# Hybrid layer step: sink attention, pooling mixer, gated feed-forward with Winograd products

A Trainium2 kernel in Tile, and a series of changes to it. Each change is traced through the code, then its result is given.

The kernel normalises the input, computes attention with sinks and a pooling branch, projects the result, and runs a gated feed-forward whose large products use a seven-product block scheme. Most of the large float32 products are made of three float32r matmuls on high and low parts; `split` writes the weights' parts with the scalar and vector engines. In the down projection `column_pair` is a generator over four chunks and eight column pairs; it accumulates products in the PSUM banks `ga`, `de` and `al` of a `tri` tile, and the vector engine adds them to `acc4`. Two generators are resumed alternately so that one pair's last product overlaps the next pair's first. Data dependencies are tracked by the framework in code order, and `step` adds by hand that all of an engine's instructions in its body come after up to twelve instructions named in `behind`.

## The inputs

The reference program's inputs, by name, type and shape:

~~~text
x_prompt: float32 [1, 512, 2048]
x_sample: float32 [8, 1, 2048]
cache_k: float32 [1, 8, 128, 4, 64]
cache_v: float32 [1, 8, 128, 4, 64]
state_pool: float32 [1, 8, 15, 1024]
meta_tokens: float32 [16, 2048]
ln_in_g: float32 [2048]
ln_in_b: float32 [2048]
w_in: float32 [1, 2048, 2560]
b_in: float32 [1, 2560]
attn_sinks: float32 [1, 16]
w_pool: float32 [1, 4, 256, 256]
pool_scale: float32 [1, 1024]
w_o: float32 [1, 2048, 2048]
ln1_g: float32 [1, 2048]
ln1_b: float32 [1, 2048]
w_gate: float32 [1, 2048, 5632]
w_up: float32 [1, 2048, 5632]
w_down: float32 [1, 5632, 2048]
ln2_g: float32 [1, 2048]
ln2_b: float32 [1, 2048]
~~~

## The kernel

This version passes the check below. Parts that the changes do not touch are left out, as marked.

~~~python
from contextlib import ExitStack, contextmanager, nullcontext
from itertools import chain
import concourse.bass as bass
import concourse.tile as tile
from concourse import mybir
from concourse._compat import with_exitstack
F32 = mybir.dt.float32
F32R = mybir.dt.float32r
AF = mybir.ActivationFunctionType
ALU = mybir.AluOpType
AX = mybir.AxisListType
P = 128
D = 2048
KT = D // P
SEQ = 512
META = 16
NS = 8
C_ALL = META + NS + SEQ
C_S = META
C_P = META + NS
NTOK = NS + SEQ
HN = NTOK // 2
XN = META + HN
XH = [slice(0, XN), slice(XN, C_ALL)]
HEAD_A = [0, 1, 2, 3, 8, 9, 10, 11]
WIN = 128
POOLH = 15
F_TILES = 44
NPAIR = F_TILES // 2
CH = 11
NCH = F_TILES // CH
ALPHA = 2.0 ** 0.25
EPS = 1e-5
NEG = -1e30
WPRIO = 400
NFILL = 8
NF = 5
NKEEP = 2
LP = 600
WK = 7
WA = 4
NWARM = 52
WB = 5
NRAW = 5
NT = 3
NG = 56
NZ = 16
FRW, RRW, MDW = 18960, 24368, 9880
WIDTH = {"pts": 512, "wh": 512, "wl": 512}
# ... lines 50 to 52 left out
SWAP = [i + 8 if i < 8 else i - 8 if i < 16 else i for i in range(32)]
HALF = [slice(0, HN), slice(HN, NTOK)]
KP = 5
WINO = [range(5), range(6, 11), range(11, 16), range(17, 22)]
PLAIN = {5: ((0, 10), (1, 0)), 16: ((2, 10), (3, 0))}
DHALF = [slice(0, NS + 256), slice(NS + 256, NTOK)]
@with_exitstack
def hybrid_step(ctx, tc, xin, w_in, w_o, w_g, w_u, w_d, w_pool, par_d, cst_d, ident_d, ln2gb, kct_d, vc_d, hist_d,
                ck_d, cv_d, sp_d, yp, ys, nkp, nvp, npp, nks, nvs, nps):
    nc = tc.nc
    PS = bass.MemoryType.PSUM
    sb = ctx.enter_context(tc.tile_pool(name="sb", bufs=1))
    dp = ctx.enter_context(tc.tile_pool(name="dp", bufs=1, space=bass.MemoryType.DRAM))
    class Region:
        def __init__(self, name, dt, w):
            self.t, self.dt, self.spare = sb.tile([P, w], dt, name=name), dt, [(0, w)]
        def take(self, w):
            for j, (a, b) in enumerate(self.spare):
                if b - a >= w:
                    self.spare[j:j + 1] = [(a + w, b)] if b - a > w else []
                    return a
# ... lines 74 to 82 left out
        def __init__(self, *regions):
            self.regions, self.rings = regions, {}
# ... lines 85 to 91 left out
        def tile(self, shape, dt, tag=None, name="", bufs=1, at=None):
            n = 1
            for d in shape[1:]:
                n *= d
            tag = tag or name
            if tag not in self.rings:
                self.ring(tag, max(n, WIDTH.get(tag, 0)), dt, bufs)
            slots, w, i = ring = self.rings[tag]
            assert n <= w and bufs == len(slots), (tag, name, n, w, bufs)
            ring[2] += 1
            reg, a = slots[i % bufs if at is None else at]
            t = reg.t[:shape[0], a:a + n]
            if len(shape) > 2:
                names = "abcd"[:len(shape) - 1]
                t = t.rearrange(f"p ({' '.join(names)}) -> p {' '.join(names)}", **dict(zip(names, shape[1:])))
            return t
        def close(self):
            for slots, w, _ in self.rings.values():
                for reg, a in slots:
                    reg.give(a, w)
# ... lines 112 to 119 left out
    par = cp.tile([P, NPAR], F32, name="par")
    onesd = cp.tile([P, P], F32, name="onesd")
    nc.gpsimd.memset(onesd, 1.0 / D)
    ident = cp.tile([P, P], F32, name="ident")
    h_d = dp.tile([KT, P, NTOK], F32, name="h_d")
    h1_d = dp.tile([KT, P, NTOK], F32, name="h1_d")
    a_d = dp.tile([2 * len(PLAIN), P, NTOK], F32, name="a_d")
    t_d = dp.tile([NPAIR, 7, P, 2, HN], F32, name="t_d")
    def row_tile(name, w=NTOK):
        return ap_.tile([P, NTOK], F32, tag="row", name=name, bufs=bufs["row"])[:, :w]
    behind = {}
    @contextmanager
    def step(*engines):
        block = nc.cur_bb.bb
        last = block.instructions[-1]
        yield
        code = block.instructions
        start = next(k for k in reversed(range(len(code))) if code[k] is last) + 1
        new = {}
        for i in code[start:]:
            if i.engine in [e.engine for e in engines]:
                new.setdefault(i.engine, []).append(i)
                for j in behind.get(i.engine, ()):
                    tc.add_manual_dep(i, j, mybir.DependencyInfo(mybir.DependencyClass.NoSync,
                                                                 mybir.DependencyReason.DATA), reason="step")
        behind.update({e: [i.name for i in v][-12:] for e, v in new.items()})
    def load_raw(src, name):
        raw = wp.tile([P, 1024], F32, tag="raw", name=f"raw_{name}", bufs=bufs["raw"])[:, :src.shape[-1]]
        with tc.high_priority(prio[0]):
            nc.sync.dma_start(raw, src)
        return raw
    def split(s, name, lo=None):
        wh, wl = [sp[0].tile(list(s.shape), F32R, tag=t, bufs=sp[1]) for t in ("wh", "wl")]
        with tc.high_priority(prio[0]):
            nc.scalar.copy(wh, s)
            last_lo[0] = (lo or nc.vector).tensor_sub(wl, s, wh.bitcast(F32)).ins
        return wh, wl
    last_lo = [None]
    def weight_sum(op, *args):
        with tc.high_priority(prio[0]):
            i = op(*args).ins
        tc.add_manual_dep(i, last_lo[0].name, mybir.DependencyInfo(mybir.DependencyClass.NoSync,
                                                                   mybir.DependencyReason.DATA), reason="sum")
    def products(out, wh, wl, hi, lo, first, last, onto=False):
        for j, o in enumerate(out):
            nc.tensor.matmul(o, wh, hi[j], start=first, stop=False, skip_group_check=onto)
            nc.tensor.matmul(o, wh, lo[j], start=False, stop=False, skip_group_check=onto)
        for j, o in enumerate(out):
            nc.tensor.matmul(o, wl, hi[j], start=False, stop=last, skip_group_check=onto)
    def full_block(src, name, out, hi, lo, low=None, apart=False, side=None, between=None):
        def mm(w, g, js):
            for kk in range(4):
# ... lines 172 to 190 left out
    def rstd_of(pool, var, n, name):
        w = var.shape[-1]
        if w < HN:
            ve, r, t = [pool.tile([P, NS], F32, tag=f"rs{i}", name=f"rs{i}_{name}", bufs=3)[:n, :w] for i in range(3)]
        else:
            ve, r, t = [pool.tile([P, HN], F32, tag="r" if i == 1 else "t", bufs=1 if i == 1 else NT) for i in range(3)]
# ... lines 197 to 204 left out
    def stats_tile(pool, name):
        return (pool.tile([P, 4, 6], F32, tag="ln_st", name=f"st_{name}", bufs=3),
                pool.tile([P, 2], F32, tag="ln_mv", name=f"mv_{name}", bufs=3))
    def stats_end(pool, st, mv, n, name):
        nc.vector.bn_aggr(mv[:n], st[:n].rearrange("p a b -> p (a b)"))
        return mv[:n, 0:1], rstd_of(pool, mv[:n, 1:2], n, name)
    mixf = {}
    with ExitStack() as sa:
        act, pa, px = Pool(rr), Pool(mid, fr, rr), Pool(mid)
        ps = sa.enter_context(tc.tile_pool(name="psA", bufs=4, space=PS))
        def mm_tile(name):
            return ps.tile([P, 512], F32, tag="mm", name=name, bufs=2)
        def aux_tile(shape, tag, name, bufs):
            return ps.tile(shape, F32, tag=tag, name=name, bufs=bufs)
        def zt_tile(name, n=C_ALL):
            return pa.tile([P, 2 * XN], F32, tag="zt", name=name, bufs=4)[:, :n]
        spans = [(0, P), (P, P), (XN, P), (XN + P, P)]
        xt = [[row_tile(f"x{i}_{c}", 512) for c in range(4)] for i in range(4)]
        xe = px.tile([P, D], F32, name="xe")
        warm = pa.tile([P, 1], F32, name="warm")
        def load_x(i, eng=nc.sync):
            r0, n = spans[i]
            for c in range(4):
                eng.dma_start(xt[i][c], xin[r0:r0 + n, c * 512:(c + 1) * 512])
        kvr, kvw = {}, {}
        def load_kvw(g, eng=nc.sync):
            for i2 in range(2):
                kvr[g, i2] = raw = wp.tile([P, 1024], F32, tag="raw", bufs=NRAW)
                eng.dma_start(raw.rearrange("p (b c) -> p b c", b=2),
                              w_in[2 * i2:2 * i2 + 2, :, g * 512:(g + 1) * 512].rearrange("b p c -> p b c"))
# ... lines 235 to 246 left out
        mv = [pa.tile([P, 3, 2], F32, name=f"mv{h}") for h in range(2)]
        nc.gpsimd.memset(mv[0], 0.0)
        def stats(i):
            st = pa.tile([P, 4, 6], F32, tag="ln_st", name=f"st{i}", bufs=3)
# ... lines 251 to 256 left out
        def stats_e():
            t = pa.tile([P, 2, 2, 256], F32, tag="s", name="sq_e", bufs=2).rearrange("p a b c -> p (a b c)")[:64]
            ac = pa.tile([P, 2, 2], F32, name="ac")[:64]
            nm = pa.tile([P, 1], F32, name="nm_e")[:64]
# ... lines 261 to 270 left out
        def normalisers(h):
            n = 3 - h
            r = rstd_of(pa, mv[h][:, :n, 1], P, f"x{h}")
            nmr = pa.tile([P, 3], F32, name=f"nmr{h}")[:, :n]
# ... lines 275 to 283 left out
        xhi = [act.tile([P, KT, xw[h]], F32R, name=f"xhi{h}") for h in range(2)]
        xlo = [act.tile([P, KT, xw[h]], F32R, name=f"xlo{h}") for h in range(2)]
        last, tps, norm = [], {}, {}
        def x_norm(h, c):
            for i in range(2):
                norm[h](xt[2 * h + i][c], i, nc.scalar)
            if h == 0:
                norm[h](xe[:64, c * 512:(c + 1) * 512], 2, nc.vector)
# ... lines 292 to 299 left out
        def x_split(h, k2):
# ... lines 301 to 313 left out
            last.append(nc.sync.dma_start(h_d[ks, :, HALF[h]].rearrange("k p c -> p k c"), y).ins)
        def in_block(i, name, c0=0, apart=False, side=None):
            halves, cs = (0, 1), (slice(c0, xw[0]), slice(0, xw[1]))
            out = [mm_tile(f"mm_{name}_{h}")[:, cs[h]] for h in halves]
            full_block(w_in[i], name, out, lambda k: [xhi[h][:, k, cs[h]] for h in halves],
                       lambda k: [xlo[h][:, k, cs[h]] for h in halves], apart=apart, side=side)
            return out
# ... lines 321 to 327 left out
        kT = pa.tile([P, 2, C_ALL], F32, name="kT")
        vtm = pa.tile([P, 5, 256], F32, name="vtm")
        vsT = pa.tile([P, 2, NS], F32, name="vsT")
        zkv = [pa.tile([P, C_ALL], F32, tag=("u", "q")[i // 2], name=f"zkv{i}", bufs=2 + i // 2) for i in range(4)]
        def kv_weights(g, blocks):
            kvw.setdefault(g, []).extend(split(kvr[g, i // 2][:, i % 2 * 512:i % 2 * 512 + 512], f"kv{g}{i}")
                                         for i in blocks)
        def kv_mm(h, k2):
            for k in (2 * k2, 2 * k2 + 1):
                sl = slice(k % 4 * P, (k % 4 + 1) * P)
                for i in range(4):
                    wh, wl = kvw[k // 4][i]
                    products([out[i]], wh[:, sl], wl[:, sl], [xhi[h][:, k, :]], [xlo[h][:, k, :]], k == 0, k == KT - 1)
        def kv_banks(h):
            return [mm_tile(f"kv{i}_{h}")[:, :xw[h]] for i in range(2)] + \
                   [aux_tile([P, 512], "sc", f"kv{i}_{h}", 4)[:, :xw[h]] for i in (2, 3)]
        three = (nc.tensor, nc.vector, nc.scalar)
        with step(*three):
# ... lines 346 to 362 left out
        for h in range(2):
            for g in range(4):
                n = h * 4 + g + 1
                with step(*three):
                    x_split(h, 2 * g + 1)
                    if n < 8 and n != 4:
                        x_norm(n // 4, n % 4)
                with step(*three):
# ... lines 371 to 401 left out
        cst = pa.tile([P, NCST], F32, name="cst")
# ... lines 403 to 408 left out
        ko = pa.tile([P, 256], F32, tag="pts", name="ko", bufs=4)
        kvs = pa.tile([P, 2, 256], F32, tag="pts", name="kvs", bufs=4)[:NS]
# ... lines 411 to 419 left out
        for i in range(2):
# ... lines 421 to 427 left out
            tq = aux_tile([P, 512], "o", f"tqv{i}", 1)
            nc.tensor.transpose(tq[:META, 0:P], z[:, 0:META], ident)
            nc.tensor.transpose(tq[:NS, P:2 * P], z[:, C_S:C_P], ident)
            nc.scalar.copy(vtm[:META, 4, fs], tq[:META, 0:P])
            nc.scalar.copy(kvs[:, 1, fs], tq[:NS, P:2 * P])
        nc.sync.dma_start(nkp, ko)
# ... lines 434 to 440 left out
        qd = pa.tile([P, 2, 8, NS], F32, name="qd")
        nc.gpsimd.memset(qd, 0.0)
        def q_block(t):
            out = in_block(4 + t, f"q{t}", META)
            z = zt_tile(f"zq{t}")
            for h, o in enumerate(out):
                nc.vector.tensor_scalar(z[:, (slice(META, XN), XH[1])[h]], o, par[:, PBIAS + 4 + t:PBIAS + 5 + t], 0.125,
                                        op0=ALU.add, op1=ALU.mult)
            q = pa.tile([P, C_ALL], F32, tag="q", name=f"q{t}", bufs=3)
            rope(z, q, f"q{t}", META)
            for j in range(2):
                h = slice(64 * j, 64 * j + 64)
# ... lines 453 to 465 left out
        def att_softmax(t, sc):
            soft[t] = []
            sink = [par[:, PSINK + HEAD_A[t] + 4 * j:PSINK + HEAD_A[t] + 4 * j + 1] for j in range(2)]
            for bh in range(2):
                s = pa.tile([P, 2, 2, 256], F32, tag="s", name=f"s{t}_{bh}", bufs=2)
                st = pa.tile([P, 4, 2, 2], F32, tag="sst", name=f"sst{t}_{bh}", bufs=2)
                mx, nm, den, es = st[:, 0], st[:, 1], st[:, 2], st[:, 3]
                for bb in range(2):
                    n = NB0 if bh == 0 and bb == 0 else 256
                    mask = cst[:, CM0:CM0 + NB0] if n == NB0 else cst[:, CM1:CM1 + 256]
                    for j in range(2):
# ... lines 477 to 481 left out
                for bb in range(2):
                    n = NB0 if bh == 0 and bb == 0 else 256
                    for j in range(2):
                        nc.scalar.activation(s[:, bb, j, :n], s[:, bb, j, :n], AF.Exp, bias=nm[:, j, bb:bb + 1],
# ... lines 486 to 490 left out
                for bb in range(2):
                    n = NB0 if bh == 0 and bb == 0 else 256
                    for j in range(2):
                        nc.vector.tensor_scalar(s[:, bb, j, :n], s[:, bb, j, :n], den[:, j, bb:bb + 1], None,
                                                op0=ALU.mult)
                soft[t].append(s)
        def att_turn(t):
            pts[t] = []
            for b in range(4):
                s, bb = soft[t][b // 2], b % 2
                tp = aux_tile([P, 2, 2, P], "sc", f"tp{t}_{b}", 4)
                pt = pa.tile([P, 2, 2, P], F32, tag="pts", name=f"pts{t}_{b}", bufs=4)
                if b == 0:
                    for j in range(2):
                        nc.tensor.transpose(tp[:META, 0, j, :], s[:, 0, j, 0:META], ident)
                        nc.tensor.transpose(tp[:, 1, j, :], s[:, 0, j, C_P:C_P + P], ident)
                    nc.scalar.copy(pt[:META, 0], tp[:META, 0])
                    nc.scalar.copy(pt[:, 1], tp[:, 1])
                else:
                    for j in range(2):
                        for c in range(2):
                            nc.tensor.transpose(tp[:, c, j, :], s[:, bb, j, c * P:(c + 1) * P], ident)
                    nc.scalar.copy(pt, tp)
                pts[t].append(pt)
        def att_values(t):
            mixf[t] = row_tile(f"mixf{t}")
            o = aux_tile([P, 4, P], "o", f"o{t}", 1)
            for b in range(4):
                for j in range(2):
                    kv = 2 * (t // 4) + j
                    for c, (vch, kn) in enumerate([(4, META), (0, P)] if b == 0 else [(b - 1, P), (b, P)]):
                        nc.tensor.matmul(o[64 * j:64 * j + 64, b, :], vtm[:kn, vch, kv * 64:kv * 64 + 64],
                                         pts[t][b][:kn, c, j, :], start=(c == 0), stop=(c == 1))
            nc.vector.tensor_copy(mixf[t][:, NS:NTOK], o.rearrange("p a b -> p (a b)"))
        def u_block(ub, apart=False, side=None):
            w = 2 << (ub // 2)
            hist = pa.tile([P, NS, POOLH], F32, tag="hist", name=f"hist{ub}", bufs=2)
            with tc.issue_after(last[-1]):
                nc.sync.dma_start(hist, hist_d[ub])
            out = in_block(12 + ub, f"u{ub}", apart=apart, side=side)
            u = pa.tile([P, C_ALL], F32, tag="u", name=f"u{ub}", bufs=2)
            bias = par[:, PBIAS + 12 + ub:PBIAS + 13 + ub]
            cur = [u] + [zt_tile(f"ws{ub}_{i}") for i in range(ub // 2 + 1)]
            if apart:
                d = pa.tile([P, NTOK], F32, name=f"d{ub}")
            else:
                d = zt_tile(f"d{ub}")
            dh = pa.tile([P, NTOK], F32R, tag="dh", name=f"dh{ub}", bufs=3)
            dl = pa.tile([P, NTOK], F32R, tag="dl", name=f"dl{ub}", bufs=3)
            dd[ub] = dh, dl
            for h, (c0, c1) in enumerate(((C_P, XN), (XN, C_ALL)) if apart else ((C_P, C_ALL),)):
                if h == 0:
                    nc.vector.tensor_scalar(u[:, NS:C_P], out[0][:, 0:META], bias, None, op0=ALU.add)
                    nc.vector.tensor_scalar(u[:, 0:NS], out[0][:, C_S:C_P], bias, None, op0=ALU.add)
                    nc.vector.tensor_scalar(u[:, C_P:XN], out[0][:, C_P:XN], bias, None, op0=ALU.add)
                if c1 == C_ALL:
                    nc.vector.tensor_scalar(u[:, XN:C_ALL], out[1], bias, None, op0=ALU.add)
                for i in range(1, len(cur)):
                    sh = 2 ** (i - 1)
                    a = c0 if h else NS + 2 ** i - 1
                    nc.vector.tensor_add(cur[i][:, a:c1], cur[i - 1][:, a:c1], cur[i - 1][:, a - sh:c1 - sh])
                nc.vector.scalar_tensor_tensor(d[:, c0 - META:c1 - META], cur[-1][:, c0:c1], 1.0 / w, u[:, c0:c1],
                                               op0=ALU.mult, op1=ALU.subtract)
                if h == 0:
                    hs = pa.tile([P, NS], F32, tag="hs", name=f"hs{ub}", bufs=2)
                    nc.vector.tensor_reduce(out=hs, in_=hist[:, :, POOLH + 1 - w:POOLH], op=ALU.add, axis=AX.X)
                    nc.vector.tensor_add(hs, hs, u[:, 0:NS])
                    nc.vector.scalar_tensor_tensor(d[:, 0:NS], hs, 1.0 / w, u[:, 0:NS], op0=ALU.mult, op1=ALU.subtract)
                ds = slice(c0 - META if h else 0, c1 - META)
                nc.scalar.copy(dh[:, ds], d[:, ds])
                nc.vector.tensor_sub(dl[:, ds], d[:, ds], dh[:, ds].bitcast(F32))
# ... lines 562 to 567 left out
            uo = pa.tile([P, 2, P], F32, tag="uo", name=f"uo{ub}", bufs=1)
# ... lines 569 to 574 left out
        dd = {}
        def pool_group(g, apart=False):
            raw = load_raw(w_pool[:, g * 512:(g + 1) * 512], f"pool{g}")
            wph, wpl = split(raw, f"pool{g}")
            kbs = [8 + 2 * g + m for m in range(2)]
            for kb in kbs:
                mixf[kb] = row_tile(f"mixf{kb}")
            for hs in ((0,), (1,)) if apart else ((0, 1),):
                for m, kb in enumerate(kbs):
                    out = [mm_tile(f"pm{g}_{m}_{h}")[:, :HN] for h in hs]
                    for k in range(2):
# ... lines 586 to 591 left out
        def sample_attention():
# ... lines 593 to 602 left out
            sT = pa.tile([P, 2, 64], F32, tag="smT", name="sT")
            nc.scalar.copy(sT.rearrange("p j n -> p (j n)"), st_.rearrange("p j t b -> p (j t b)"))
            prod = pa.tile([P, 8, NS], F32, tag="smp", name="prod")
            nc.vector.tensor_add(prod, qd[:, 0], qd[:, 1])
            for i in range(2):
                ts = slice(4 * i, 4 * i + 4)
                nc.vector.tensor_mul(prod[:, ts, :], prod[:, ts, :], kT[:, i:i + 1, C_S:C_P].to_broadcast([P, 4, NS]))
            yield
            sp = aux_tile([P, 512], "pt", "smp", 1)
            for j in range(2):
                nc.tensor.transpose(sp[:64, j * P:(j + 1) * P], sT[:, j, :], ident)
            nc.tensor.matmul(sp[:64, 256:258], prod.rearrange("p t b -> p (t b)"), cst[:, CIND:CIND + 2],
                             start=True, stop=True)
            sm = pa.tile([64, 2, 130], F32, tag="sm", name="sm")
# ... lines 617 to 619 left out
            m = pa.tile([64, 2], F32, tag="smm", name="smm")
            nc.vector.reduce_max(out=m, in_=sm, axis=AX.X)
            nc.vector.tensor_scalar(m, m, -1.0, None, op0=ALU.mult)
            den = pa.tile([64, 2], F32, tag="smd", name="smd")
# ... lines 624 to 628 left out
            ss = pa.tile([64, 2, 64], F32, tag="sms", name="sms")
# ... lines 630 to 635 left out
            pT = pa.tile([P, 3, 8, NS], F32, tag="spT", name="spT")
# ... lines 637 to 641 left out
            for b in range(NS):
                vc = vcs[b // 4][:, b % 4]
                for t4 in range(2):
                    for j in range(2):
                        kv = 2 * t4 + j
                        nc.tensor.matmul(so[64 * j:64 * j + 64, 4 * t4:4 * t4 + 4, b], vc[:, kv * 64:kv * 64 + 64],
                                         pT[:, j, 4 * t4:4 * t4 + 4, b], start=True, stop=True)
            sv = pa.tile([P, 8, NS], F32, tag="sv", name="sv")
# ... lines 650 to 670 left out
        for t in range(8):
# ... lines 672 to 678 left out
            done, us = us, []
            names = order[t].split()
            block(names[0])
            if t == 6:
# ... lines 683 to 713 left out
    ps, banks = scope.enter_context(tc.tile_pool(name="psB", bufs=8, space=PS)), 8
    def bank(name, w=HN):
        return ps.tile([P, 512], F32, tag="bank", name=name, bufs=banks)[:, :w]
    def slot(name, shape=(2, HN), at=None):
        return gp.tile([P, *shape], F32R, tag="g", name=name, bufs=NG, at=at)
# ... lines 719 to 728 left out
    def pair(d, k2, h):
        return d[2 * k2:2 * k2 + 2, :, HALF[h]].rearrange("k p c -> p k c")
    def t_tile(name):
        return pb.tile([P, 2, HN], F32, tag="t", name=name, bufs=NT)
    def fill_tile(name, at):
        return pb.tile([P, 2, HN], F32, tag="fill", name=name, bufs=NF, at=at)
# ... lines 735 to 755 left out
    def out_proj(h, side=None):
        zs = pb.tile([P, HN], F32, tag="zs", bufs=2)
# ... lines 758 to 790 left out
    def put(name, i, s):
        hi, lo = bop[name][i]
        nc.scalar.copy(hi, s)
        nc.vector.tensor_sub(lo, s, hi.bitcast(F32))
    def ln1(h, zs):
        mp = bank(f"mean{h}")
        nc.tensor.matmul(mp, onesd, zs, start=True, stop=True)
        mean = pb.tile([P, HN], F32, tag="zs", bufs=2)
# ... lines 799 to 823 left out
        else:
            def centre(k2):
                a = z1[1][k2]
                nc.vector.tensor_sub(a, a, both(mean))
# ... lines 828 to 830 left out
            r = pb.tile([P, HN], F32, tag="r", bufs=1)
# ... lines 832 to 883 left out
    class Set:
        def __init__(self, w, i, name):
            self.w, self.i, self.name = w, i, name
            self.raw, self.bk, self.p1, self.s3, self.next, self.made = {}, {}, None, False, None, {}
        def q(self, r, c):
            if (r, c) not in self.raw:
                self.raw[r, c] = load_raw(self.w[self.i + (NPAIR if r else 0), :, c * 1024:(c + 1) * 1024],
                                          f"{self.name}_{r}{c}")
            return self.raw[r, c]
        def s(self, t, a, b, op):
            weight_sum(op, self.q(*t), self.q(*a), self.q(*b))
            return self.q(*t)
        def early(self):
            self.s((1, 0), (0, 0), (1, 0), nc.vector.tensor_sub)
            self.s3 = True
        def source(self, n):
            if n not in self.made:
                self.made[n] = {
# ... lines 902 to 906 left out
            return self.made[n]
        def prod(self, n, bk, first=True, halves=(0, 1)):
            b = {1: "b11", 2: "b21", 3: "b22", 4: "t4", 5: "t1", 6: "t2", 7: "t3"}[n]
            src = self.source(n)
            for g in halves:
                wh, wl = split(src[:, g * 512:(g + 1) * 512], f"{self.name}_{n}{g}")
                if g == 0 and n == 1:
                    self.early()
                if g == 0 and n == 3 and self.next and (self.next.p1 is not None or self.next.bk):
                    self.next.early()
                for kk in range(4):
                    k = 4 * g + kk
                    sl = slice(kk * P, (kk + 1) * P)
                    hi, lo = bop[b][k // 2]
                    products([bk], wh[:, sl], wl[:, sl], [hi[:, k % 2, :]], [lo[:, k % 2, :]], k == 0 and first, k == 7, True)
# ... lines 922 to 995 left out
        def out(j):
            if j == 0:
                nc.vector.tensor_mul(go[0][:, HALF[0]], go[0][:, HALF[0]], c11)
            else:
                nc.vector.tensor_mul(go[1], go[1], uo[1])
# ... lines 1001 to 1007 left out
    def staged(go, i):
# ... lines 1009 to 1023 left out
        for n, y in ((1, go[1]), (3, t12), (5, t34)):
            hi, lo = [t_tile(f"{x}{n}_{i}").rearrange("p a c -> p (a c)") for x in ("sh", "sl")]
            nc.scalar.copy(hi.bitcast(F32R), y)
            nc.vector.tensor_sub(lo.bitcast(F32R), y, hi)
            for j, y in enumerate((hi, lo)):
                nc.sync.dma_start(t_d[i, n:n + 2, :, j, :].rearrange("n p c -> p n c"),
                                  y.rearrange("p (n c) -> p n c", n=2))
# ... lines 1031 to 1042 left out
    fills = [s.ahead(n) for n in (1, 2) for s in sets[:NKEEP]]
    for j, s in enumerate(sets[NKEEP + 1::2][:NFILL]):
        if j % 2 == 0:
            f = fill_tile(f"fill{j}", (2 + j // 2) % NF)
        fills.append(s.ahead(1, f[:, j % 2, :]))
    pe = nc.tensor
    for f in (fills[0], g1, fills[0]):
        with step(pe):
            next(f)
    for j, f in enumerate(fills[1:]):
        with tc.high_priority(LP if j < 9 else 0):
            next(g1, None)
# ... lines 1055 to 1060 left out
    order = [rows[0][(rows[2] + i) % 16] for i in range(16)]
    end = sorted(a for _, a in order)[-2:]
    assert end[1] == end[0] + NTOK
    nxt = raws[2] % NRAW
    raws[0] = raws[0][nxt:] + raws[0][:nxt] + [(fr, end[0])]
    raws[2] = 0
    rows[0] = sorted((x for x in order if x[1] not in end), key=lambda x: x[1])
    rows[2] = -(6 * NPAIR + 2 * (NPAIR - len(PLAIN))) % 14
    bufs.update(raw=NRAW + 1, row=14)
    side = ()
    for j, i in enumerate(turn):
        go = gate_out(sets[2 * j], i, side or ())
        side = up_out(sets[2 * j + 1], go, i)
    scope.close()
    scope = ExitStack()
    ps, banks = scope.enter_context(tc.tile_pool(name="psC", bufs=8, space=PS)), 2
    raws[0].pop()
    fr.give(end[0], 2 * NTOK)
    for p in (wp, ap_, pb, sp[0]):
        p.close()
# ... lines 1081 to 1087 left out
    rp.rings["wd"] = [[(fr, x) for x in up + [fr.take(1280) for _ in range(4)]], 1280, 0]
    acc4, af, ah, al_, made = [], [], [], [], {}
    free = [*range(32, 40), *range(48, 56), *range(8), *range(40, 48), *range(8, 32)]
    ORDER = (1, 7, 2, 6, 4, 5, 3)
    sync = nc.sync
    ops, wd, given = [{n: [] for n in ORDER} for _ in range(NCH)], {}, [0]
    def load_ops(c, k):
        for n in ORDER:
            while k and len(ops[c][n]) < KP:
                i = WINO[c][len(ops[c][n])]
                t = slot(f"op{c}_{n}_{i}", at=free[given[0] % NG])
                given[0] += 1
# ... lines 1100 to 1103 left out
    def load_w(c, j):
        if c == NCH:
            return
        with step(sync):
            for r in range(2):
                raw = rp.tile([P, 2 * KP * P], F32, tag="wd", name=f"wd{c}_{j}_{r}", bufs=8)
                o = P * (c % 2)
                nc.sync.dma_start(raw, w_d[c, j + 8 * r, :, o:o + 2 * KP * P])
                v = raw.rearrange("p (k b c) -> p b k c", k=KP, b=2)
                wd[c, j, r, 0], wd[c, j, r, 1] = v[:, 0], v[:, 1]
            if c == 0:
                acc4.append(accp.tile([P, 4, HN], F32, tag="acc", name=f"acc{j}", bufs=8))
                for r in range(2):
                    nc.sync.dma_start(acc4[j][:, 2 * r:2 * r + 2, :].rearrange("p a c -> p (a c)"), h1_d[j + 8 - 8 * r])
# ... lines 1118 to 1120 left out
    def load_plain(q):
        if q < 4:
            pl[q] = plp.tile([P, 4, 4, P], F32, tag="pl", name=f"pl{q}", bufs=3)
            for f, (c, x) in enumerate(places):
                nc.sync.dma_start(pl[q][:, f], w_d[c, 4 * q:4 * q + 4, :, x * P:(x + 1) * P].rearrange("m p c -> p m c"))
    def split_plain(q):
        for f in range(4):
            with step(nc.scalar, nc.vector):
                ws[q, f] = split(pl[q][:, f].rearrange("p m c -> p (m c)"), f"dp{q}_{f}")
    def plain_first():
        nonlocal pb, zp, plp
        rp.close()
        plp = Pool(fr)
        at = [up[0], up[0] + 2048, 0]
        plp.rings["pl"] = [[(fr, x) for x in at], 2048, 0]
        for x in at:
            fr.spare = [z for y in fr.spare for z in ((y[0], min(y[1], x)), (max(y[0], x + 2048), y[1])) if z[0] < z[1]]
        pb.close()
        pb, zp = Pool(fr), Pool(Region("mid_c", F32, MDW))
        sp[0].close()
        keep = gp.rings["g"][0][8:16]
        for reg, x in gp.rings["g"][0]:
            if (reg, x) not in keep and reg is rr:
                reg.give(x, 2 * HN)
        sp[:] = [Pool(rr), KT]
        WIDTH.update(wh=512, wl=512)
        def fits(x):
            return any(a <= x and x + 512 <= b for a, b in rr.spare)
        order = [x for a, b in rr.spare[::-1] for x in range(a, b, 512) if fits(x)]
        early = [x for x in order if x >= keep[-1][1]]
        order = early + [x for x in order if x < keep[0][1] and x >= 5120] + [x for x in order if x < 5120]
        order = order[:2 * KT]
        for i, t in enumerate(("wh", "wl")):
            sp[0].rings[t] = [[(rr, x) for x in order[i::2]], 512, 0]
        for x in order:
            rr.spare = [z for y in rr.spare for z in ((y[0], min(y[1], x)), (max(y[0], x + 512), y[1])) if z[0] < z[1]]
        for q in range(3):
            with step(sync):
                load_plain(q)
        split_plain(0)
    def column_pair(c, j):
        A = {(r, b): wd[c, j, r, b] for r in range(2) for b in range(2)}
        tri = ps.tile([P, 3, 512], F32, tag="tri", name=f"tri{c}_{j}", bufs=2)[:, :, :HN]
        ga, de, al = [tri[:, i, :] for i in range(3)]
        ac = acc4[j]
        if c == 0:
            for r in range(2):
                h = ac[:, 2 * r:2 * r + 2, :]
                nc.scalar.activation(h, h, AF.Copy, scale=ALPHA)
        def products_of(n, bk, src, first):
            if (c, j, n) in made:
                wh, wl = made.pop((c, j, n))
            else:
                with step(nc.scalar, nc.vector) if c == NCH - 1 and (n == 2 or j == 7) else nullcontext():
                    wh, wl = split(src(), f"d{c}_{j}_{n}")
            for k in range(KP):
                hi, lo = ops[c][n][k][:, 0, :], ops[c][n][k][:, 1, :]
                products([bk], wh[:, k, :], wl[:, k, :], [hi], [lo], k == 0 and first, k == KP - 1, True)
        def add(t, a, b, op):
            weight_sum(op, A[t], A[a], A[b])
            return A[t]
        source = {1: lambda: A[0, 0], 7: lambda: add((1, 0), (0, 0), (1, 0), nc.vector.tensor_sub), 2: lambda: A[0, 1],
                  6: lambda: add((1, 0), (1, 1), (1, 0), nc.vector.tensor_sub), 4: lambda: A[1, 1],
                  5: lambda: add((0, 0), (1, 0), (0, 0), nc.vector.tensor_add),
                  3: lambda: add((0, 1), (0, 1), (1, 0), nc.vector.tensor_sub)}
        def prod(n, bk, first=True):
            products_of(n, bk, source[n], first)
        def gather(a, b):
            nc.vector.tensor_add(a, a, b)
        if c == NCH - 1 and j == 7:
            raw = {}
            def sums(*ns):
                for n in ns:
                    with step(nc.scalar, nc.vector):
                        raw[n] = source[n]()
            def early(*ns):
                for n in ns:
                    with step(nc.scalar, nc.vector):
                        made[c, j, n] = split(raw[n], f"d{c}_{j}_{n}")
            def collect(a, b):
                with step(nc.vector):
                    gather(a, b)
            both = lambda x: x.rearrange("p (o c) -> p o c", o=1).to_broadcast([P, 2, HN])
            x, y = [ps.tile([P, 512], F32, tag=f"end{i}", name=f"end{i}", bufs=1)[:, :HN] for i in range(2)]
            with step(nc.tensor):
                prod(1, al)
            yield
            with step(nc.tensor):
                prod(7, ga)
            sums(2, 4)
            early(2)
            sums(6, 5)
            early(6)
            sums(3)
            yield
            with step(nc.tensor):
                prod(2, de)
            collect(ac[:, 1:3, :], tri[:, 0::2, :])
            early(4)
            yield
            with step(nc.tensor):
                prod(6, al, False)
            early(5, 3)
            yield
            with step(nc.tensor):
                prod(4, ga, False)
            yield
            with step(nc.tensor):
                prod(5, x)
            yield
            with step(nc.tensor):
                prod(3, y)
            plain_first()
            collect(ac[:, 0:2, :], both(al))
            collect(ac[:, 0, :], ga)
            collect(ac[:, 2:4, :], tri[:, 1:3, :])
            collect(ac[:, 1::2, :], both(x))
            collect(ac[:, 3, :], y)
            yield
            return
        prod(1, al)
        yield
        prod(7, ga)
        gather(ac[:, 1:3, :], tri[:, 0::2, :])
        yield
        prod(2, de)
        yield
        prod(6, al, False)
        gather(ac[:, 0, :], al)
        yield
        prod(4, ga, False)
        yield
        prod(5, al, False)
        gather(ac[:, 0:2, :], tri[:, 0::2, :])
        yield
        if c == NCH - 1 and j == 6:
            made[c, j, 3] = split(source[3](), f"d{c}_{j}_3")
            yield
        prod(3, al, False)
        gather(ac[:, 2:4, :], tri[:, 1:3, :])
        yield
    load_w(0, 0)
    load_ops(0, 10)
    load_w(0, 1)
    load_ops(0, 25)
    load_w(0, 2)
    load_w(0, 3)
    pairs = [(c, j) for c in range(NCH) for j in range(8)]
    g, before = [column_pair(0, j) for j in range(2)]
    for i in range(6):
        next(g)
        next(before)
    next(g)
    load_w(0, 4)
    for x, (c, j) in enumerate(pairs[2:], 2):
        g = column_pair(c, j)
        end = x + 1 == len(pairs)
        next(g)
        if end:
            next(before)
            next(g)
        with step(nc.tensor) if end else nullcontext():
            next(before)
        if x + 3 < len(pairs):
            load_w(*pairs[x + 3])
        for i in range(end, 5):
            next(g)
            if c + 1 < NCH:
                if j < 7 and i == 0:
                    load_ops(c + 1, 3 if c else 5 if j == 6 else 4)
                elif j == 7:
                    load_ops(c + 1, (4, 0, 5, 0, 5)[i])
            elif j <= 2 * len(PLAIN):
                if j and i == 1:
                    f, t = j - 1, af[j - 1]
                    ah.append(slot(f"ah{f}", (NTOK,), 8 + 2 * f))
                    al_.append(slot(f"al{f}", (NTOK,), 9 + 2 * f))
                    with step(nc.scalar, nc.vector):
                        nc.scalar.copy(ah[f], t)
                        nc.vector.tensor_sub(al_[f], t, ah[f].bitcast(F32))
                if j < 2 * len(PLAIN) and i == 0:
                    af.append(slot(f"af{j}", (NTOK,), 16 + j).bitcast(F32))
                    with step(sync):
                        nc.sync.dma_start(af[j], a_d[j])
        before = g
    next(before)
    acc = [acc4[m % 8][:, 2 - 2 * (m // 8):4 - 2 * (m // 8), :].rearrange("p a c -> p (a c)") for m in range(KT)]
    scope.close()
    ps, banks = ctx.enter_context(tc.tile_pool(name="psD", bufs=8, space=PS)), 8
    def down_first(q, between=None):
        hs = DHALF[0]
        out = [bank(f"d{4 * q + i}", hs.stop) for i in range(4)]
        if q < 3:
            split_plain(q + 1)
        for f in range(4):
            wh, wl = ws[q, f]
            if f == 2 and between:
                between()
            with step(nc.tensor):
# ... lines 1320 to 1326 left out
    gb = [[(zp if i and q else pb).tile([P, 512], F32, name=f"gb{i}_{q}") for q in range(4)] for i in range(2)]
    pe, dve, act_ = nc.tensor, nc.vector, nc.scalar
    epsc = pb.tile([P, 1], F32, name="epsc")
    nc.gpsimd.memset(epsc, EPS)
    small = lambda w, name: pb.tile([P, w], F32, name=name)
    class Rows:
# ... lines 1333 to 1348 left out
        def out(self, q, tp, hs=slice(0, 512), n=0):
            if hs.start == 0:
                self.z.append(zp.tile([P, 512], F32, tag="z", name=f"z{self.k}_{q}", bufs=NZ))
# ... lines 1352 to 1360 left out
        def part(self, q):
            with step(pe):
                tp = self.turn(q, slice(0, 512), False)
            self.out(q, tp)
        def onto(self, q, between=None):
            for n, hs in enumerate([slice(0, 256), slice(256, 512)] if (self.k, q) == (3, 3) else [slice(0, 512)]):
                for f in range(4):
                    with step(pe):
                        if f == 0:
                            tp = self.turn(q, hs, True)
                        products([tp], ah[f][:, self.cs], al_[f][:, self.cs], [ws[q, f][0][:, hs]], [ws[q, f][1][:, hs]],
                                 False, f == 3, True)
                    if f == 0 and between:
                        between()
                self.out(q, tp, hs, n)
        def aggregate(self):
            with step(dve):
                nc.vector.bn_aggr(self.mv, self.st.rearrange("p a b -> p (a b)"))
        def mean(self):
            with step(act_):
                nc.scalar.activation(junk[:, 0:4], self.sum, AF.Identity, scale=-1.0 / D, accum_out=self.mu)
        def square(self, q):
            with step(act_):
                nc.scalar.activation(junk, self.z[q], AF.Square, bias=self.mu, accum_out=self.sq[:, q:q + 1])
        def variance(self):
            with step(act_):
                nc.scalar.activation(junk[:, 0:4], self.sq, AF.Identity, scale=1.0 / D, accum_out=self.var)
# ... lines 1388 to 1399 left out
        def centre(self, q):
            with step(dve):
                nc.vector.scalar_tensor_tensor(self.z[q], self.z[q], self.mu, gb[0][q], op0=self.op, op1=ALU.mult)
# ... lines 1403 to 1411 left out
    class Sample:
        def __init__(self):
# ... lines 1414 to 1419 left out
            self.z, self.sq = [pb.tile([P, KT, NS], F32, name=n) for n in ("zs", "zq")]
            self.gc = pb.tile([P, 2, KT, 1], F32, name="gc")
# ... lines 1422 to 1429 left out
        def gather(self, js):
            for j in js:
                with step(act_):
                    nc.scalar.copy(self.z[:, j::8, :], acc4[j][:, 0::2, 0:NS])
# ... lines 1434 to 1447 left out
        def close(self):
            v = self.total(self.sq, "zv")
            ve, t, self.r = [small(NS, f"{n}_s") for n in ("ve", "t", "r")]
            with step(dve):
                nc.vector.tensor_scalar(ve, v, EPS, None, op0=ALU.add)
            with step(act_):
                nc.scalar.activation(t, ve, AF.Sqrt)
            yield
            r = self.r
            with step(dve):
                nc.vector.reciprocal(r, t)
                nc.vector.tensor_mul(t, r, r)
                nc.vector.tensor_mul(t, t, ve)
                nc.vector.tensor_scalar(t, t, -0.5, 1.5, op0=ALU.mult, op1=ALU.add)
                nc.vector.tensor_mul(r, r, t)
            yield
            with step(dve):
                z, gc = self.z, self.gc
                nc.vector.tensor_mul(z, z, self.wide(r))
                nc.vector.tensor_mul(z, z, gc[:, 0].to_broadcast([P, KT, NS]))
                nc.vector.tensor_add(z, z, gc[:, 1].to_broadcast([P, KT, NS]))
            yield
        def end(self):
            with step(pe):
                to = bank("to", P)
# ... lines 1473 to 1555 left out
    for q in range(2):
# ... lines 1557 to 1560 left out
        y = zp.tile([P, 512], F32, tag="z", name=f"y{q}", bufs=NZ)
# ... lines 1562 to 1572 left out
    def blocks(w):
        k, m = w.shape
        return np.ascontiguousarray(w.reshape(k // P, P, m // P, P).transpose(2, 1, 0, 3)).reshape(m // P, P, k)
# ... lines 1576 to 1626 left out
_OUTS = [(512, 2048), (8, 2048), (128, 256), (128, 256), (15, 1024), (8, 128, 256), (8, 128, 256), (8, 15, 1024)]
_SHAPES = [(1, 512, 2048), (8, 1, 2048), (1, 1, 128, 4, 64), (1, 1, 128, 4, 64), (1, 1, 15, 1024),
           (1, 8, 128, 4, 64), (1, 8, 128, 4, 64), (1, 8, 15, 1024)]
def kernel(**inputs):
# ... lines 1631 to 1635 left out
    for name, a in _layout({k: _np.asarray(v) for k, v in inputs.items()}).items():
        a = _np.ascontiguousarray(a)
        arrays[f"in_{name}_dram"] = a
        args.append(nc.dram_tensor(f"in_{name}_dram", a.shape, mybir.dt.from_np(a.dtype), kind="ExternalInput").ap())
    for i, shape in enumerate(_OUTS):
        args.append(nc.dram_tensor(f"out_{i}_dram", shape, F32, kind="ExternalOutput").ap())
# ... lines 1642 to 1646 left out
~~~

## The check

Each version is built for the chip and then run in the instruction-level simulator with its race detector on. The run must end, and the outputs must be finite and agree with the reference within bounds. A version can fail by a data race (a PSUM bank conflict among them), a semaphore race, a deadlock, NaN or inf, wrong values, a read of memory that it has not written, or a refusal by the build. The simulator fills memory that was never written with NaN and refuses most reads of bytes that still belong to an earlier tile. Tile gives a tile its slot at its first write; tiles of one tag take their slots in the order in which the code first writes them, while other ready work may be reordered; a deadlock over slots is found when the kernel is built.

## Change 1, to the kernel above

~~~diff
--- before.py
+++ after.py
@@ -1253,9 +1253,6 @@
         prod(5, al, False)
         gather(ac[:, 0:2, :], tri[:, 0::2, :])
         yield
-        if c == NCH - 1 and j == 6:
-            made[c, j, 3] = split(source[3](), f"d{c}_{j}_3")
-            yield
         prod(3, al, False)
         gather(ac[:, 2:4, :], tri[:, 1:3, :])
         yield
@@ -1274,16 +1271,11 @@
     load_w(0, 4)
     for x, (c, j) in enumerate(pairs[2:], 2):
         g = column_pair(c, j)
-        end = x + 1 == len(pairs)
         next(g)
-        if end:
-            next(before)
-            next(g)
-        with step(nc.tensor) if end else nullcontext():
-            next(before)
+        next(before)
         if x + 3 < len(pairs):
             load_w(*pairs[x + 3])
-        for i in range(end, 5):
+        for i in range(5):
             next(g)
             if c + 1 < NCH:
                 if j < 7 and i == 0:
@@ -1303,7 +1295,8 @@
                     with step(sync):
                         nc.sync.dma_start(af[j], a_d[j])
         before = g
-    next(before)
+    with step(nc.tensor):
+        next(before)
     acc = [acc4[m % 8][:, 2 - 2 * (m // 8):4 - 2 * (m // 8), :].rearrange("p a c -> p (a c)") for m in range(KT)]
     scope.close()
     ps, banks = ctx.enter_context(tc.tile_pool(name="psD", bufs=8, space=PS)), 8
~~~

The change drops the early split of product 3 for `j == 6` in the last chunk, resumes the last pair like the others, and wraps the final `next(before)` in `step(nc.tensor)`. Two things are to be checked: whether the `behind` names tied to the matmuls of `prod(3, y)` all belong to earlier instructions, and whether every `column_pair` generator is still resumed through its last product.

`step` reads `behind` only once its body has run: `for j in behind.get(i.engine, ())` stands below `yield`. The last resumption of pair (3, 7) contains `with step(nc.tensor):` around `prod(3, y)`. `products` issues three matmuls per `k`, so with `KP = 5` that inner step covers fifteen, and at its exit the tensor entry of `behind` becomes the fourth to the fifteenth of them. The outer step then closes over the same fifteen and ties each one to those twelve names.

So the first matmul of product 3 waits for the fifteenth. The fifteenth accumulates in bank `y` after the first, which carries the start flag, and is besides tied to itself. The circle is closed: none of the fifteen can be scheduled, nor `collect(ac[:, 3, :], y)`, which reads their bank.

The resumptions are in order. Pair (3, 7) gets one, five from `range(5)` and the final one, seven for seven products; the `j == 6` pair gets six and one. The nested step alone deadlocks the build.

Verdict: it deadlocks.

Result: the version deadlocked.

~~~text
DeadlockException: cap-gate deadlock; caps={fr_sb_56: 1, rr_sb_56: 1, mid_a_sb_56: 1, o_psA_69: 1, sc_psA_69: 4, pt_psA_69: 1, mm_psA_69: 2, mid_b_sb_56: 1, bank_psB_3872: 8, tri_psC_15807: 2, end0_psC_15807: 1, end1_psC_15807: 1, mid_c_sb_56: 1, bank_psD_20180: 8}: Deadlock detected!
  line 1635, in kernel: with tile.TileContext(nc, schedule_with_timeline_sim=True, auto_bufs=True) as tc:
~~~

## Change 2, to the kernel above

~~~diff
--- before.py
+++ after.py
@@ -1213,23 +1213,18 @@
             early(6)
             sums(3)
             yield
-            with step(nc.tensor):
-                prod(2, de)
+            prod(2, de)
             collect(ac[:, 1:3, :], tri[:, 0::2, :])
             early(4)
             yield
-            with step(nc.tensor):
-                prod(6, al, False)
+            prod(6, al, False)
             early(5, 3)
             yield
-            with step(nc.tensor):
-                prod(4, ga, False)
-            yield
-            with step(nc.tensor):
-                prod(5, x)
-            yield
-            with step(nc.tensor):
-                prod(3, y)
+            prod(4, ga, False)
+            yield
+            prod(5, x)
+            yield
+            prod(3, y)
             plain_first()
             collect(ac[:, 0:2, :], both(al))
             collect(ac[:, 0, :], ga)
@@ -1253,9 +1248,6 @@
         prod(5, al, False)
         gather(ac[:, 0:2, :], tri[:, 0::2, :])
         yield
-        if c == NCH - 1 and j == 6:
-            made[c, j, 3] = split(source[3](), f"d{c}_{j}_3")
-            yield
         prod(3, al, False)
         gather(ac[:, 2:4, :], tri[:, 1:3, :])
         yield
@@ -1274,16 +1266,11 @@
     load_w(0, 4)
     for x, (c, j) in enumerate(pairs[2:], 2):
         g = column_pair(c, j)
-        end = x + 1 == len(pairs)
         next(g)
-        if end:
-            next(before)
-            next(g)
-        with step(nc.tensor) if end else nullcontext():
-            next(before)
+        next(before)
         if x + 3 < len(pairs):
             load_w(*pairs[x + 3])
-        for i in range(end, 5):
+        for i in range(5):
             next(g)
             if c + 1 < NCH:
                 if j < 7 and i == 0:
@@ -1303,7 +1290,8 @@
                     with step(sync):
                         nc.sync.dma_start(af[j], a_d[j])
         before = g
-    next(before)
+    with step(nc.tensor):
+        next(before)
     acc = [acc4[m % 8][:, 2 - 2 * (m // 8):4 - 2 * (m // 8), :].rearrange("p a c -> p (a c)") for m in range(KT)]
     scope.close()
     ps, banks = ctx.enter_context(tc.tile_pool(name="psD", bufs=8, space=PS)), 8
~~~

The change removes `step(nc.tensor)` from the last pair's products 2, 6, 4, 5 and 3, drops the `j == 6` early split and the special resumption, and wraps the final `next(before)` in `step(nc.tensor)`. Two things are to be checked: whether the `behind` names used by that final step all belong to earlier instructions, and whether tracked dependencies alone keep the unwrapped products correct in `al` and `ga`.

The seventh resumption of pair (3, 7) issues `prod(3, y)` bare, then `plain_first()` and five `collect` calls. The steps entered inside it are `step(sync)`, `step(nc.scalar, nc.vector)` and `step(nc.vector)`, and `step` files names by `i.engine`, so the tensor entry is untouched. When the outer step closes, that entry holds the last twelve of the fifteen matmuls of `prod(7, ga)`, emitted in the second resumption. The step's edges point product 3 back to them only. The resumptions are 1 + 5 + 1 = 7 for this pair and 6 + 1 = 7 for `j == 6`.

`ga`, `de` and `al` are rows of `[P, 3, 512]`, one bank each. Products 1 and 7 start `al` and `ga`; the first `collect` reads `tri[:, 0::2, :]`, those two banks; products 6 and 4 follow in code with `first` False, so they add. Read-after-write holds the `collect` behind products 1 and 7, and write-after-read holds 6 and 4 behind the `collect`. `al` then contains 1 + 6 and `ga` 7 + 4. `de`, `x` and `y` are each started once in a bank of their own.

Verdict: it passes the check.

Result: the version passed the check.

## Change 3, on top of change 2

~~~diff
--- before.py
+++ after.py
@@ -1202,11 +1202,9 @@
                     gather(a, b)
             both = lambda x: x.rearrange("p (o c) -> p o c", o=1).to_broadcast([P, 2, HN])
             x, y = [ps.tile([P, 512], F32, tag=f"end{i}", name=f"end{i}", bufs=1)[:, :HN] for i in range(2)]
-            with step(nc.tensor):
-                prod(1, al)
-            yield
-            with step(nc.tensor):
-                prod(7, ga)
+            prod(1, al)
+            yield
+            prod(7, ga)
             sums(2, 4)
             early(2)
             sums(6, 5)
~~~

The change also takes `step(nc.tensor)` off `prod(1, al)` and `prod(7, ga)`, so only the final `next(before)` orders the last pair's matmuls by hand. Two things are to be checked: whether `al` and `ga` are started, read by `collect` and accumulated onto in that order without the steps, and whether the older `behind` entry for the tensor engine leaves the final step an acyclic order.

`prod(1, al)` is emitted in the last pair's first resumption, `prod(7, ga)` in its second, the `collect` of `tri[:, 0::2, :]` in its third, `prod(6, al, False)` in its fourth and `prod(4, ga, False)` in its fifth. The start flag is `k == 0 and first`, so `al` and `ga` are started once each. The `collect` reads what products 1 and 7 wrote, and products 6 and 4 write what the `collect` read. Both relations are tracked on the `tri` tile in code order, so start, read and accumulation keep their sequence with no step.

`behind.update` runs when a step closes and takes names from `code`, instructions already emitted. The tensor entry met by the final step was therefore written by a step that closed earlier; the steps inside the final resumption are for `sync`, scalar and vector. The fifteen matmuls of `prod(3, y)` get edges back to those names. Tracked edges also point back in code, and `tri` has two slots, with pair (3, 5) finished before pair (3, 7) begins. The earliest unscheduled instruction is always free to go, so the order is acyclic.

Verdict: it passes the check.

Result: the version passed the check.

## Change 4, to the kernel above

~~~diff
--- before.py
+++ after.py
@@ -516,9 +516,9 @@
             mixf[t] = row_tile(f"mixf{t}")
             o = aux_tile([P, 4, P], "o", f"o{t}", 1)
             for b in range(4):
-                for j in range(2):
-                    kv = 2 * (t // 4) + j
-                    for c, (vch, kn) in enumerate([(4, META), (0, P)] if b == 0 else [(b - 1, P), (b, P)]):
+                for c, (vch, kn) in enumerate([(4, META), (0, P)] if b == 0 else [(b - 1, P), (b, P)]):
+                    for j in range(2):
+                        kv = 2 * (t // 4) + j
                         nc.tensor.matmul(o[64 * j:64 * j + 64, b, :], vtm[:kn, vch, kv * 64:kv * 64 + 64],
                                          pts[t][b][:kn, c, j, :], start=(c == 0), stop=(c == 1))
             nc.vector.tensor_copy(mixf[t][:, NS:NTOK], o.rearrange("p a b -> p (a b)"))
~~~

The change swaps the `j` and `c` loops in `att_values`, so the two heads' accumulation groups in `o` are open together for each `b`. Two things are to be checked: whether the `start` matmul of `j = 1` leaves the written-bits of the `j = 0` partitions in that bank set, and whether each matmul keeps its `vtm` and `pts` operands and its `start` and `stop` flags.

`o` is `[P, 4, P]` in float32, 512 columns, one 2 KiB bank. Its outputs are 64 partitions each: 0 to 63 for `j = 0`, 64 to 127 for `j = 1`. The Trainium skill's page "PSUM — Partial Sum Buffer" states that a starting matmul clears written-bits over its bank only in the 32-partition quadrants that it writes. The start of `j = 1` clears quadrants 2 and 3; the bits of `j = 0` lie in quadrants 0 and 1 and stay set, so its `c = 1` matmul adds. Both groups of one `b` end before `b + 1` starts, and that later start clears bits, leaving finished data alone. Accesses of two engines to one bank of a tile are serialised in code order; two matmuls keep code order in the queue.

`kv = 2 * (t // 4) + j` is computed inside the inner loop; `vch` and `kn` come from `b` and `c`; `pts[t][b][:kn, c, j, :]` uses both indices. The same sixteen matmuls are emitted. For each `b` and `j`, `c = 0` starts and `c = 1` stops, and `tensor_copy` reads `o` after all of them.

Verdict: it passes the check.

Result: the version passed the check.

## Change 5, to the kernel above

~~~diff
--- before.py
+++ after.py
@@ -1202,11 +1202,9 @@
                     gather(a, b)
             both = lambda x: x.rearrange("p (o c) -> p o c", o=1).to_broadcast([P, 2, HN])
             x, y = [ps.tile([P, 512], F32, tag=f"end{i}", name=f"end{i}", bufs=1)[:, :HN] for i in range(2)]
-            with step(nc.tensor):
-                prod(1, al)
-            yield
-            with step(nc.tensor):
-                prod(7, ga)
+            prod(1, al)
+            yield
+            prod(7, ga)
             sums(2, 4)
             early(2)
             sums(6, 5)
~~~

The change takes `step(nc.tensor)` off `prod(1, al)` and `prod(7, ga)` of the last column pair and keeps it on the later products. Two things are to be checked: whether `collect` of `tri[:, 0::2, :]` still reads `al` and `ga` after products 1 and 7 and before 6 and 4, and whether the remaining tensor steps can be scheduled from an older `behind` entry.

`prod(1, al)` is emitted in the last pair's first resumption and `prod(7, ga)` in its second. The third emits `prod(2, de)` and then `collect(ac[:, 1:3, :], tri[:, 0::2, :])`, which reads rows 0 and 2 of `tri`, that is `ga` and `al`. `prod(6, al, False)` and `prod(4, ga, False)` come in the fourth and fifth. Tracked dependencies on the `tri` tile make the `collect` wait for the thirty matmuls of products 1 and 7, and make products 6 and 4 wait for the `collect`. It reads exactly those two products.

The first tensor step in the last iteration is now the one around `next(before)`, which emits the fifteen matmuls of product 3 for `j == 6`; its split is already in `made`, and this path enters no other tensor step. Its edges go to the names in `behind`, written by a step that closed earlier. Product 2 then points to the last twelve of that product, and 6, 4, 5 and 3 each to the one before. The final `next(before)` is bare, so the step of `prod(3, y)` lies within no other. Every edge points to earlier code.

Verdict: it passes the check.

Result: the version passed the check.

## Change 6, to the kernel above

~~~diff
--- before.py
+++ after.py
@@ -1253,9 +1253,6 @@
         prod(5, al, False)
         gather(ac[:, 0:2, :], tri[:, 0::2, :])
         yield
-        if c == NCH - 1 and j == 6:
-            made[c, j, 3] = split(source[3](), f"d{c}_{j}_3")
-            yield
         prod(3, al, False)
         gather(ac[:, 2:4, :], tri[:, 1:3, :])
         yield
@@ -1273,11 +1270,9 @@
     next(g)
     load_w(0, 4)
     for x, (c, j) in enumerate(pairs[2:], 2):
-        g = column_pair(c, j)
-        end = x + 1 == len(pairs)
+        g, end = column_pair(c, j), x + 1 == len(pairs)
         next(g)
         if end:
-            next(before)
             next(g)
         with step(nc.tensor) if end else nullcontext():
             next(before)
~~~

The change drops the early split of product 3 for `j == 6`, which is now split when its product is issued, after the last pair's first two resumptions. Two things are to be checked: whether the `wh` and `wl` slots of that later split can be freed without waiting on a matmul ordered behind it, and whether both generators are still resumed through their last product.

The split of product 3 for `j == 6` is now emitted inside `next(before)`, after the last pair's splits 1, 7, 2 and 6. The pool's `tile` deals slots by `slots[i % bufs if at is None else at]`, and `split` gives no `at`. The kernel above put splits 7, 2 and 6 between that split and its matmuls, so its `wh` and `wl` rings have at least four slots. The moved split is fifth in the row 1, 7, 2, 6, 3; its slots last held split 1 or an older one, and all matmuls of those are emitted already. Its tracked waits therefore go to earlier matmuls. The step around `next(before)` ties the fifteen matmuls of this product to `prod(7, ga)`, also earlier, and products 2, 6, 4, 5 and 3 of the last pair follow them. The split sits under `nullcontext()`, since `n` is 3 and `j` is 6, so no tensor step is nested.

The `j == 6` pair has seven yields and gets 1 + 5 resumptions, then one more. The last pair gets two, four from `range(end, 5)` with `end` true, and the final one: seven. Both reach product 3.

Verdict: it passes the check.

Result: the version passed the check.

## Change 7, to the kernel above

~~~diff
--- before.py
+++ after.py
@@ -1218,18 +1218,14 @@
             collect(ac[:, 1:3, :], tri[:, 0::2, :])
             early(4)
             yield
-            with step(nc.tensor):
-                prod(6, al, False)
+            prod(6, al, False)
             early(5, 3)
             yield
-            with step(nc.tensor):
-                prod(4, ga, False)
-            yield
-            with step(nc.tensor):
-                prod(5, x)
-            yield
-            with step(nc.tensor):
-                prod(3, y)
+            prod(4, ga, False)
+            yield
+            prod(5, x)
+            yield
+            prod(3, y)
             plain_first()
             collect(ac[:, 0:2, :], both(al))
             collect(ac[:, 0, :], ga)
~~~

The change takes `step(nc.tensor)` off products 6, 4, 5 and 3 of the last column pair, leaving products 1, 7 and 2 stepped. Two things are to be checked: whether products 6 and 4 add onto `al` and `ga` only after the first `collect` has read them, and whether `down_first`'s tensor steps wait for psC's banks without a `behind` entry for those products.

The first `collect`, of `tri[:, 0::2, :]`, is emitted in the third resumption; `prod(6, al, False)` comes in the fourth and `prod(4, ga, False)` in the fifth. Each writes a bank which that `collect` read, so the tracked write-after-read dependency holds both back until the vector engine has taken products 1 and 7. `first` is False, so no start flag clears the written-bits and both add: `al` becomes 1 + 6, `ga` 7 + 4. Products 5 and 3 start the banks `x` and `y`, and the closing `collect` calls follow all four in code.

After the pair, the tensor entry of `behind` names the last twelve matmuls of `prod(2, de)`, and the next tensor step is tied to those. What guards the banks is their allocation. psC holds two `tri` tiles of three banks plus `end0` and `end1`, eight in all, and psD's `bank` tag asks for eight. A tile is released only after all its accessors, here the unstepped matmuls and the `collect` calls reading them, and a new tile gets its place at its first write. The wait is therefore present, and it points to earlier code.

Verdict: it passes the check.

Result: the version passed the check.

## Change 8, to the kernel above

~~~diff
--- before.py
+++ after.py
@@ -1209,13 +1209,14 @@
                 prod(7, ga)
             sums(2, 4)
             early(2)
-            sums(6, 5)
+            sums(6)
+            collect(ac[:, 1:3, :], tri[:, 0::2, :])
+            sums(5)
             early(6)
             sums(3)
             yield
             with step(nc.tensor):
                 prod(2, de)
-            collect(ac[:, 1:3, :], tri[:, 0::2, :])
             early(4)
             yield
             with step(nc.tensor):
~~~

The change moves the last pair's first `collect` ahead of `sums(5)`, `early(6)` and `prod(2, de)`, changing its place in the vector engine's step chain. Two things are to be checked: whether no split that `prod(1, al)` or `prod(7, ga)` needs is ordered behind this `collect`, and whether `tri[:, 0::2, :]` then holds exactly products 7 and 1 when it is read.

The splits of products 1 and 7 are emitted inside `products_of`, in the first and second resumptions, ahead of `sums(2, 4)`. The moved `collect` stands after `sums(6)`: its step ties it to that sum on the vector engine, and its read of `tri` makes it wait for the thirty matmuls of products 1 and 7. Of the weight splits, those matmuls need 1 and 7 alone, both earlier in the vector chain. What now waits for the `collect` is `sums(5)`, `early(6)`, `sums(3)` and the later splits, which serve products 6, 4, 5 and 3. Split 2 comes from `early(2)`, before it. The chain has no circle.

`tri[:, 0::2, :]` is `ga` and `al`. At the new place `prod(1, al)` and `prod(7, ga)` are emitted, each having started its bank; `prod(6, al, False)` and `prod(4, ga, False)` come two and three resumptions later and wait by write-after-read. The `collect` adds product 7 to `ac` row 1 and product 1 to row 2. The sums keep the order 6, 5, 3, so `A[1, 0]` is updated before 5 and 3 read it.

Verdict: it passes the check.

Result: the version passed the check.

## Change 9, on top of change 6

~~~diff
--- before.py
+++ after.py
@@ -1270,15 +1270,13 @@
     next(g)
     load_w(0, 4)
     for x, (c, j) in enumerate(pairs[2:], 2):
-        g, end = column_pair(c, j), x + 1 == len(pairs)
+        g = column_pair(c, j)
         next(g)
-        if end:
-            next(g)
-        with step(nc.tensor) if end else nullcontext():
+        with step(nc.tensor) if x + 1 == len(pairs) else nullcontext():
             next(before)
         if x + 3 < len(pairs):
             load_w(*pairs[x + 3])
-        for i in range(end, 5):
+        for i in range(5):
             next(g)
             if c + 1 < NCH:
                 if j < 7 and i == 0:
~~~

The change resumes the last pair once instead of twice before the `j == 6` pair's product 3, keeps `step(nc.tensor)` around that product, and always resumes `g` five times. Two things are to be checked: whether the tensor steps entered during `next(before)` never nest so that `behind` names only earlier matmuls, and whether the resumptions of `g` and `before` cover all seven products.

The first resumption of the last pair runs `with step(nc.tensor):` around `prod(1, al)` and leaves that step before it yields. Only then does the loop open its own tensor step around `next(before)`. There the `j == 6` generator runs its ordinary end: `prod(3, al, False)`, a `gather` and `yield`. `products_of` splits under `nullcontext()`, because `n` is 3 and `j` is 6, so no tensor step is opened inside. At its exit `behind` names the last twelve matmuls of product 1; the fifteen of this product point to them, and `prod(7, ga)` in turn points to this product. Products 2, 6, 4, 5 and 3 follow, and the final `next(before)` is bare. Every name is of an earlier matmul.

Each generator has seven yields, one per product in the order 1, 7, 2, 6, 4, 5, 3. The `j == 6` pair gets one `next(g)`, five from `range(5)` and the stepped one: seven. The last pair gets one, five and the final one: seven. In its iteration `c + 1 < NCH` is false and `j` is 7, above `2 * len(PLAIN)`, so the changed range moves no load.

Verdict: it passes the check.

Result: the version passed the check.

## Change 10, on top of change 2

~~~diff
--- before.py
+++ after.py
@@ -1213,7 +1213,8 @@
             early(6)
             sums(3)
             yield
-            prod(2, de)
+            with step(nc.tensor):
+                prod(2, de)
             collect(ac[:, 1:3, :], tri[:, 0::2, :])
             early(4)
             yield
@@ -1267,7 +1268,8 @@
     for x, (c, j) in enumerate(pairs[2:], 2):
         g = column_pair(c, j)
         next(g)
-        next(before)
+        with step(nc.tensor) if x + 1 == len(pairs) else nullcontext():
+            next(before)
         if x + 3 < len(pairs):
             load_w(*pairs[x + 3])
         for i in range(5):
@@ -1290,8 +1292,7 @@
                     with step(sync):
                         nc.sync.dma_start(af[j], a_d[j])
         before = g
-    with step(nc.tensor):
-        next(before)
+    next(before)
     acc = [acc4[m % 8][:, 2 - 2 * (m // 8):4 - 2 * (m // 8), :].rearrange("p a c -> p (a c)") for m in range(KT)]
     scope.close()
     ps, banks = ctx.enter_context(tc.tile_pool(name="psD", bufs=8, space=PS)), 8
~~~

The change puts `step(nc.tensor)` back on `prod(2, de)`, adds it around the `j == 6` pair's last `next(before)`, and removes it from the final `next(before)`. Two things are to be checked: whether the wrapped `next(before)` contains no further tensor step that would make `behind` name its own matmuls, and whether unstepped `prod(3, y)` completes before `collect` reads `y` and psD reuses the banks.

The wrapped `next(before)` resumes the `j == 6` pair for the seventh time, after one and five. It runs `prod(3, al, False)`, a `gather` and `yield`. The split inside `products_of` is under `nullcontext()`, as `n` is 3 and `j` is 6, so the body holds fifteen matmuls and no tensor step. When the wrapper closes, `behind` names the last twelve matmuls of the last pair's `prod(1, al)`, emitted one resumption earlier. `prod(7, ga)` and `prod(2, de)` then chain behind in code order. The last pair's seventh resumption is bare and its own product 3 has no step, so nothing nests there.

`prod(3, y)` writes the bank `end1` with a start at `k == 0`, and `collect(ac[:, 3, :], y)` comes after it in code. Tracked read-after-write makes the vector add wait for all fifteen matmuls. The psD tiles come after `scope.close()`. `end1` is released once all its accessors, these matmuls and that `collect`, are done, and psD's `bank` tiles get their places at first write. The read and the reuse are both ordered without a `behind` entry.

Verdict: it passes the check.

Result: the version passed the check.
